# A change to a kernel

A Trainium2 kernel in raw Bass. Each change is traced through the code before it is run; then its result is given, and at the end why.

## The inputs

From the reference program:

~~~python
D_MODEL = 2048
BATCH = 1
SEQ = 512
DEPTH = 1
GRID_W = 64
ROPE_THETA = 10000.0
Q_BLOCK = 128
RMS_EPS = 1e-6
MLA_HEADS = 8
MLA_Q_RANK = 512
MLA_KV_RANK = 256
MLA_NOPE_DIM = 128
MLA_ROPE_DIM = 64
MLA_V_DIM = 128
GQA_HEADS = 8
GQA_KV_HEADS = 2
GQA_HEAD_DIM = 128
GQA_GROUP = GQA_HEADS // GQA_KV_HEADS
N_EXPERTS = 16
EC_CAPACITY = 2
EXPERT_FF = 1024
IN_WIDTHS = (
    MLA_Q_RANK,
    MLA_KV_RANK,
    MLA_ROPE_DIM,
    GQA_HEADS * GQA_HEAD_DIM,
    GQA_KV_HEADS * GQA_HEAD_DIM,
    GQA_KV_HEADS * GQA_HEAD_DIM,
    D_MODEL,
    D_MODEL,
)
IN_COLS = sum(IN_WIDTHS)
IN_SPLITS = tuple(int(s) for s in np.cumsum(IN_WIDTHS)[:-1])
kernel_name = "hybrid_mla_gqa_axial_ec_moe_encoder"
_drawn_inputs = setup_inputs
def setup_inputs(seed: int = 0) -> dict:
    key = jax.random.key(seed)
    ks = jax.random.split(key, 24)
    f32 = jnp.float32
    L = DEPTH
    def w(k, shape, fan_in):
        return jax.random.normal(k, shape, f32) * (fan_in ** -0.5)
    def gain(k, shape):
        return 1.0 + 0.02 * jax.random.normal(k, shape, f32)
    return {
        "x": jax.random.normal(ks[0], (BATCH, SEQ, D_MODEL), f32),
        "c": jax.random.normal(ks[1], (BATCH, D_MODEL), f32),
        "w_ada": w(ks[2], (L, D_MODEL, 6 * D_MODEL), D_MODEL),
        "b_ada": 0.02 * jax.random.normal(ks[3], (L, 6 * D_MODEL), f32),
        "g_mix": gain(ks[4], (L, D_MODEL)),
        "w_in": w(ks[5], (L, D_MODEL, IN_COLS), D_MODEL),
        "g_cq": gain(ks[6], (L, MLA_Q_RANK)),
        "g_ckv": gain(ks[7], (L, MLA_KV_RANK)),
        "w_uq": w(ks[8], (L, MLA_Q_RANK, MLA_HEADS * (MLA_NOPE_DIM + MLA_ROPE_DIM)), MLA_Q_RANK),
        "w_ukv": w(ks[9], (L, MLA_KV_RANK, MLA_HEADS * (MLA_NOPE_DIM + MLA_V_DIM)), MLA_KV_RANK),
        "g_qn": gain(ks[10], (L, GQA_HEAD_DIM)),
        "g_kn": gain(ks[11], (L, GQA_HEAD_DIM)),
        "w_br_a": w(ks[12], (L, MLA_HEADS * MLA_V_DIM, D_MODEL), MLA_HEADS * MLA_V_DIM),
        "w_br_b": w(ks[13], (L, GQA_HEADS * GQA_HEAD_DIM, D_MODEL), GQA_HEADS * GQA_HEAD_DIM),
        "w_out": w(ks[14], (L, D_MODEL, D_MODEL), D_MODEL),
        "g_ffn": gain(ks[15], (L, D_MODEL)),
        "w_router": w(ks[16], (L, D_MODEL, N_EXPERTS), D_MODEL),
        "w_e_gate": w(ks[17], (L, N_EXPERTS, D_MODEL, EXPERT_FF), D_MODEL),
        "w_e_up": w(ks[18], (L, N_EXPERTS, D_MODEL, EXPERT_FF), D_MODEL),
        "w_e_down": w(ks[19], (L, N_EXPERTS, EXPERT_FF, D_MODEL), EXPERT_FF),
        "g_final": gain(ks[20], (D_MODEL,)),
    }
def setup_inputs(seed=0):
    import zlib
    import numpy as np
    out = dict(_drawn_inputs(seed))
    spreads = {}
    factors = {'g_mix': 6.085,
     'g_cq': 8.0,
     'g_ckv': 8.0,
     'g_qn': 8.0,
     'g_kn': 7.905,
     'g_ffn': 2.917,
     'g_final': 2.875}
    for name, (base, spread) in spreads.items():
        noise = np.random.default_rng([zlib.crc32(name.encode()), seed]).standard_normal(out[name].shape)
        drawn = base * np.exp(spread * noise) if base else spread * noise
        out[name] = __import__('jax').numpy.asarray(drawn.astype(out[name].dtype))
    for name, factor in factors.items():
        out[name] = (out[name] * factor).astype(out[name].dtype)
    return out
~~~

## The kernel

This version passes the check below. Parts that the changes do not touch are left out, as marked.

~~~python
import math
from contextlib import ExitStack
import numpy as np
import concourse.bass as bass
from concourse import mybir
P = 128
D = 2048
S = 512
T = S // P
KD = D // P
QR, KVR, ROPE, DH = 512, 256, 64, 128
HM, HG, KVG = 8, 8, 2
# ... lines 13 to 16 left out
W = 512
EPS = 1e-6
# ... lines 19 to 21 left out
ADA_W, NADA = 1024, 4
ADA_BLOCKS = 6 * D // ADA_W
ADA_FIRST = 4
AHEAD = 5
ADA_AT = [(0, 1), (2, 3, 4), (5, 6, 7), (8, 9), (10, 11), (12, 13), (14, 15), ()]
# ... lines 27 to 33 stand in the diff
N_EXP = N_OUT + 32
G_Z, G_GATE = 0, 20
# ... lines 36 to 40 left out
QUERY = [8, 9, 10, 11, 13, 14, 15, 16]
ROWS = 4
KG = KD // ROWS
DJ = ROWS // 2
STEPS = KD // 2
# ... lines 46 to 51 stand in the diff
    half = ROPE // 2
    freqs = (np.float32(10000.0) ** (-np.arange(half, dtype=np.float32) / np.float32(half))).astype(np.float32)
# ... lines 54 to 59 left out
    cc, sc = tables(t % 64)
# ... lines 61 to 73 left out
def encoder_block(nc, x, c, w_ada, b_ada, g_mix, w_in, g_cq, g_ckv, w_uq, w_ukv, g_qn, g_kn,
# ... lines 75 to 79 left out
    x_v = x[0].rearrange("(t p) d -> p t d", p=P)
    out_v = out[0].rearrange("(t p) d -> p t d", p=P)
    w_ada_v = w_ada[0].rearrange("(k p) n -> p k n", p=P)
# ... lines 83 to 95 left out
    with ctx:
        KB = 1024
# ... lines 98 to 106 left out
        def at(region, offset, name, shape, dt=F32):
            size = 4 * math.prod(shape[1:])
            assert offset + size <= sizes[region], (name, offset, size)
            return nc.alloc_sbuf_tensor_at(name, shape, dt, offset=base[region] + offset)
# ... lines 111 to 113 left out
        ada_tile = at("ada", 0, "ada_tile", [P, NADA, ADA_W])
        ada_acc = at("ada", 16 * KB, "ada_acc", [P, ADA_W])
        ada_cols = at("A", 70 * KB, "ada_cols", [P, ADA_W])
        sil32 = at("ada", 16 * KB, "sil32", [P, KD, 32])
        zeros = at("ada", 18 * KB, "zeros", [P, W])
        sh_tile = at("B", 13 * KB, "sh_tile", [P, 4, ADA_W])
        sh_tiles = [sh_tile[:, i, :] for i in range(4)] + [ada_tile[:, i, :] for i in range(NADA)]
        sh_acc = [at("B", (29 + 4 * i) * KB, f"sh_acc{i}", [P, ADA_W]) for i in range(2)]
        sc_rows = at("B", 0, "sc_rows", [P, W])
# ... lines 123 to 140 left out
        first_scale = at("A", 0, "first_scale", [P, 8, ADA_W])
# ... lines 142 to 167 left out
        res = [at("A", 8 * i * KB, f"res{i}", [P, D]) for i in (0, 1, 6, 7)]
        def in_ring(c):
            return c - sum(o < c for o in ONCE)
        def expert_slot(p, c):
            if not (isinstance(p, int) and p == 0):
                return (c + 8) % NSLOT
            return NSLOT + ONCE.index(c) if c in ONCE else in_ring(c) % NSLOT
        def expert_full(p, c):
# ... lines 176 to 182 stand in the diff
        def wide_full(p, m):
            n = wide_slot(m)
            count = 16 * USES * p + 16 * ((m + 4) // 6)
            return [(e_full[2 * n + i], count) for i in range(2 if n == 5 else 1)]
# ... lines 187 to 189 left out
        x_sb = at("B", 0, "x_sb", [P, T, D])
        zc = at("B", 0, "zc", [P, T, LAT])
# ... lines 192 to 233 left out
        def small(name, shape, dt=F32):
            o = small_at[0]
            small_at[0] += (4 * math.prod(shape[1:]) + 31) // 32 * 32
            return at("small", o, name, shape, dt)
        ident = small("ident", [P, P])
        iota = small("iota", [P, 64])
        qtab = small("qtab", [P, S])
# ... lines 241 to 247 stand in the diff
        rstd = small("rstd", [P, 16])
        unused = small("unused", [P, 1])
        ssq2 = small("ssq2", [P, T, 4])
        zssq = small("zssq", [P, 16, T])
        zr = small("zr", [P, 16, T])
        eps_c = small("eps_c", [P, 1])
        nmax = small("nmax", [P, 2, 8])
        rsum = small("rsum", [P, 2, 8])
        aff = small("aff", [P, T, 2 * NE])
        fold4 = small("fold4", [P, NE])
        slots = small("slots", [P, T, NE + 2])
# ... lines 259 to 265 stand in the diff
        def sem(name):
            return ctx.enter_context(nc.semaphore(name))
# ... lines 268 to 274 stand in the diff
        ada_done, ada_col_done, ada_col_ready = sem("ada_done"), sem("ada_col_done"), sem("ada_col_ready")
        act_seq, dve_seq = sem("act_seq"), sem("dve_seq")
        a1_ready = sem("a1_ready")
        std_ready, rstd_ready, xn_ready = sem("std_ready"), sem("rstd_ready"), sem("xn_ready")
        xT_done, xT_act, xT_dve = sem("xT_done"), sem("xT_act"), sem("xT_dve")
        h32_ready, hT_hi_ready, hT_lo_ready = sem("h32_ready"), sem("hT_hi_ready"), sem("hT_lo_ready")
        sh_full = [sem(f"sh_full{i}") for i in range(4)]
        sc_used, sc_rows_ready, sc_col_done, sh_done = sem("sc_used"), sem("sc_rows_ready"), sem("sc_col_done"), sem("sh_done")
# ... lines 283 to 305 left out
        once_full = [sem(f"once_full{i}") for i in range(len(ONCE))]
# ... lines 307 to 312 left out
        scat_done, scat_added = sem("scat_done"), sem("scat_added")
# ... lines 314 to 332 stand in the diff
            if i in (KEYS0, KEYS1):
# ... lines 334 to 346 left out
        def _(sp):
            def load_chunk(n, c, src):
                sp.wait_ge(lo_ready, n + 1)
                width = src.shape[2]
                sp.dma_start(stage[:, c % NSTAGE, :, 0:width], src).then_inc(stage_full[c % NSTAGE], 16)
# ... lines 352 to 385 stand in the diff
                    i, full, _ = shift_slot(m)
                    sp.dma_start(sh_tiles[i], w_ada_v[:, m % KD, ADA_W * (m // KD):ADA_W * (m // KD + 1)]).then_inc(full, 16)
            def load_latent(n):
                c8, col, width = n // 2, QR * (n % 2), (QR, KVW)[n % 2]
                load_chunk(N_Z + n, n, w_in_v[:, 2 * c8:2 * c8 + 2, col:col + width])
# ... lines 391 to 418 stand in the diff
                load_gqa(24 + c8)
                half, u = c8 // 4, c8 % 4
                if c8 < NCOR:
                    sp.wait_ge(hT_lo_ready, 2 * KD)
# ... lines 423 to 443 left out
            def load_tables():
                sp.wait_ge(cor_added, 8)
                for dst, a, b in ((rope_kc, C_KC, C_KS), (rope_ks, C_KS, C_GC)):
                    sp.dma_start(dst[:, :, :], consts[:, a:b].rearrange("p (t f) -> p t f", t=T)).then_inc(tab_in, 16)
                for dst, a, b in ((rope_gc, C_GC, C_GS), (rope_gs, C_GS, C_GS + 256)):
                    sp.dma_start(dst[:, :, :, :], consts[:, a:b].rearrange("p (t h f) -> p t h f", t=T, h=2)).then_inc(tab_in, 16)
# ... lines 450 to 474 left out
            sp.wait_ge(ada_done, NADA + KD * (ADA_BLOCKS - ADA_FIRST))
# ... lines 476 to 497 left out
            sp.dma_start(w_rt[:, :, :].rearrange("p (k j) n -> p k j n", j=ROWS), w_router_v).then_inc(wr_in, 16)
            sp.dma_start(tri[:, :], consts[:, C_TRI:C_END]).then_inc(wr_in, 16)
            for t in range(T):
                sp.wait_ge(m_lo, min(KD, 4 * t + 7))
                sp.dma_start(x1[:, t, :], x_v[:, t, :]).then_inc(x1_in, 16)
# ... lines 503 to 505 left out
            def load_first_chunk(c):
                stage_of, step, e = c // (2 * STEPS), c % (2 * STEPS) // 2, c % 2
                src = (w_gate_v, w_up_v, w_down_v)[stage_of][step // 2][:, e:e + 1, step % 2 * 4 * W:(step % 2 + 1) * 4 * W]
                slot = e_slot[expert_slot(0, c)]
                sp.dma_start(slot[:, :, :].rearrange("p j n -> p (j n)").unsqueeze(1), src).then_inc(expert_full(0, c)[0], 16)
            def load_wide_chunk(p, m):
                stage_of, g, e = m // (2 * KG), m % (2 * KG) // 2, m % 2
                src = (w_gate_v, w_up_v, w_down_v)[stage_of][g][:, ds(2 * p + e, 1), :]
                n = wide_slot(m)
                if n < 5:
                    sp.dma_start(e_wide[n][:, :].unsqueeze(1), src).then_inc(e_full[2 * n], 16)
                else:
                    for i in range(2):
                        slot = e_slot[2 * n + i][:, :, :].rearrange("p j n -> p (j n)").unsqueeze(1)
                        sp.dma_start(slot, src[:, :, i * 4 * W:(i + 1) * 4 * W]).then_inc(e_full[2 * n + i], 16)
            def load_last_chunk(c):
# ... lines 522 to 524 left out
                if step < STEPS // 2:
                    rows = slice(step % 2 * 2, step % 2 * 2 + 2)
                    dst, src = slot[:, :, :], w_down_last_v[step // 2, expert, :, rows, 0:2 * W]
                else:
                    jd, u = 2 + (step - STEPS // 2) // 2, step % 2
                    dst = slot[:, :, :].rearrange("p j (i n) -> p (j i) n", n=W)
                    src = w_down_last_v[u, expert, :, :, jd * W:(jd + 1) * W]
                sp.dma_start(dst, src).then_inc(last_full(c)[0], 16)
# ... lines 533 to 572 left out
        @block.tensor
# ... lines 574 to 585 stand in the diff
                for i in range(8):
                    at_col = (8 // ROWS * (i % ROWS) + i // ROWS if by_rows else i) * P
                    piece = (ada_cols if by_rows else ada_acc)[:, at_col:at_col + P]
                    last = mm(bank[7][:, i:i + 1], piece, ones[:, 0:1], start=True, stop=True)
# ... lines 590 to 592 left out
            def later_columns(r, by_rows=False):
                ada_columns(r - 2, ada_done, KD * (r - ADA_FIRST + 1) + NADA, by_rows=by_rows)
            def dense_block(n0, g0, chunks, k0, act_hi, act_lo, weights_stationary, ready=None, ready_from=0, before=None, free_from=None, end_at=None):
                for cc in range(chunks):
# ... lines 597 to 602 left out
                    for b in range(4):
# ... lines 604 to 606 left out
                        for i, (a, w) in enumerate(passes):
                            if b == 0 and i == 2:
                                pe.wait_ge(lo_ready, n0 + cc + 1 + NSTAGE)
                            for kk in range(2):
                                first = cc == 0 and i == 0 and kk == 0
                                end = cc == (end_at or chunks) - 1 and i == 2 and kk == 1
                                k = 2 * cc + kk + k0
                                if weights_stationary:
                                    last = mm(bank[b][:, :], w[:, s, kk, b * P:(b + 1) * P], a[:, k, :], start=first, stop=end)
                                else:
                                    last = mm(bank[b][:, :], a[:, k, b * P:(b + 1) * P], w[:, s, kk, :], start=first, stop=end)
                        if b == 3:
# ... lines 619 to 647 stand in the diff
                        parts = [(bank[4 + b][:, 0:KVW], 0, KVW)]
# ... lines 649 to 655 stand in the diff
                            end = cc == 7 and i == 2 and kk == 1 and not (second and b < 2)
                            for acc, w0, w1 in parts:
                                last = mm(acc, a[:, 2 * cc + kk, b * P:(b + 1) * P], w[:, s, kk, w0:w1], start=first, stop=end)
                    if b == 3:
                        last.then_inc(chunk_used, 1)
                    elif cc == 7:
                        last.then_inc(acc_done, 1)
            for t in range(T):
                pe.wait_ge(xn_ready, t + 1)
                for i in range(4):
                    if t:
                        pe.wait_ge((xT_act, xT_dve)[i // 2], 2 * (t - 1) + i % 2 + 1)
                    for kk in range(4):
# ... lines 669 to 697 stand in the diff
                    shift_columns(1)
# ... lines 699 to 708 left out
            def correction_rows(cc):
                if cc == 0:
                    pe.wait_ge(cor_rows_ready, 2)
                    for half, b in ((0, 6), (1, 4)):
                        mm(bank[b][:, 0:HALF], ones[:, :], cor_rows[:, half, :], start=True, stop=True).then_inc(cor_done, 1)
# ... lines 714 to 815 left out
            def times_v(a, kt):
# ... lines 817 to 823 left out
                mm(bank[4][:, :], v, pT[:, kt % 2, :], start=kt == 0, stop=kt == 3).then_inc(pv_done, 1)
# ... lines 825 to 1159 left out
            for t in range(T):
                pe.wait_ge(scat_added, 16 * (PAIRS - 1) + 8 + t + 1)
                mm(bank[4 + t][:, :], selT[:, t * P:(t + 1) * P].bitcast(F32), y32[3][:, :], start=True, stop=True).then_inc(scat_done, 1)
        @block.scalar
        def _(act):
            A = nc.scalar.activation
            def hi(n, c, width=W):
                act.wait_ge(stage_full[c % NSTAGE], 2 * (n - c % NSTAGE) + 16)
                act.wait_ge(chunk_used, n + 1)
                A(w_hi[:, c % NSPLIT, :, 0:width], stage[:, c % NSTAGE, :, 0:width], ACT.Copy).then_inc(hi_ready, 1)
# ... lines 1170 to 1177 stand in the diff
                    act.wait_ge(xT_done, 4 * t + i + 1)
                    A(xT[:, 4 * i:4 * i + 4, t * P:(t + 1) * P], bank[i][:, :].rearrange("p (k q) -> p k q", k=4), ACT.Copy).then_inc(xT_act, 1)
            for t in range(T):
                act.wait_ge(x_in[t], 16)
                if t:
                    act.wait_ge(act_seq, t)
                A(junk[:, :], x_sb[:, t, :], ACT.Square, accum_out=ssq[:, t:t + 1]).then_inc(act_seq, 1)
                act.wait_ge(act_seq, t + 1)
                A(rstd[:, t:t + 1], ssq[:, t:t + 1], ACT.Sqrt, bias=eps_c[:, :], scale=1.0 / D).then_inc(std_ready, 1)
# ... lines 1187 to 1198 stand in the diff
                act.wait_ge(hT_lo_ready, k + 1)
                A(xT[:, k, :], xT[:, k, :], ACT.Identity, scale=a1[:, k:k + 1], bias=modcol[:, k:k + 1]).then_inc(h32_ready, 1)
                act.wait_ge(h32_ready, k + 1)
                act.wait_ge(chunk_used, N_Z + k // 2 * 2 + 2 + NSPLIT)
# ... lines 1203 to 1216 stand in the diff
                wait_bank(act, 0, b, N_Z + 15)
                A(zc[:, b, 0:QR], bank[b][:, :], ACT.Copy).then_inc(acc_free, 1)
# ... lines 1219 to 1227 left out
            def latent_squares(col, size, stat, first):
                for t in range(T):
                    act.wait_ge(act_seq, first + t)
                    A(zjunk[:, 0:size], zc[:, t, col:col + size], ACT.Square, accum_out=zssq[:, stat, t:t + 1]).then_inc(act_seq, 1)
# ... lines 1232 to 1260 left out
            def item_hi(i):
                dst, _, gain = transposition(i)
                act.wait_ge(pro_done, i + 1)
                src = bank[5 if i > QUERY[0] else 4 + i % 2][:, :]
                if gain is None:
                    A(dst, src, ACT.Copy).then_inc(pro_hi, 1)
                else:
                    A(dst, src, ACT.Copy, scale=gain).then_inc(pro_hi, 1)
# ... lines 1269 to 1282 left out
            def gate_block(j, first, last_block=False):
                for cc in range(2, 8):
# ... lines 1285 to 1294 left out
                    if first and cc == 6:
# ... lines 1296 to 1298 left out
                        A(zr[:, 13, :], zssq[:, 13, :], ACT.Sqrt, bias=eps_c[:, :], scale=1.0 / KVR).then_inc(zstd_ready, 1)
                for b in range(4):
                    wait_bank(act, G_GATE // 4 + j, b, N_GATE + 8 + 8 * j)
                    act.wait_ge(sig_out[b], 16 * j + 16)
                    A(sig[:, b, :], bank[b][:, :], ACT.Sigmoid).then_inc(acc_free, 1)
# ... lines 1304 to 1420 left out
            A(rstd[:, 8:12], ssq[:, 4:8], ACT.Sqrt, bias=eps_c[:, :], scale=1.0 / D).then_inc(std2_ready, 1)
# ... lines 1422 to 1462 left out
            def final_std(t):
                act.wait_ge(std3_ready, t + 1)
                A(ssq[:, 12 + t:13 + t], ssq[:, 8 + t:9 + t], ACT.Sqrt, bias=eps_c[:, :], scale=1.0 / D).then_inc(rstd3_ready, 1)
            def act_pair(p, first, last_pair):
# ... lines 1467 to 1473 left out
                for j in range(2):
                    A(sg[:, j, :], bank[j][:, :], ACT.Sigmoid).then_inc(sgm_ready, 1)
# ... lines 1476 to 1504 left out
        def _(dve):
            V = nc.vector
            seq = [0]
            def link(ins):
                seq[0] += 1
                ins.then_inc(dve_seq, 1)
                dve.wait_ge(dve_seq, seq[0])
            def lo(n, c, width=W):
                dve.wait_ge(hi_ready, n + 1)
                V.tensor_tensor(w_lo[:, c % NSPLIT, :, 0:width], stage[:, c % NSTAGE, :, 0:width],
                                w_hi[:, c % NSPLIT, :, 0:width].bitcast(F32), ALU.subtract).then_inc(lo_ready, 1)
            dve.sem_inc(lo_ready, NSTAGE)
            dve.sem_inc(ada_done, NADA)
# ... lines 1518 to 1521 left out
            V.memset(ones[:, :], 1.0)
# ... lines 1523 to 1541 stand in the diff
                    V.tensor_copy(xT[:, 4 * i:4 * i + 4, t * P:(t + 1) * P], bank[i][:, :].rearrange("p (k q) -> p k q", k=4)).then_inc(xT_dve, 1)
            for t in range(T):
                dve.wait_ge(std_ready, t + 1)
                V.reciprocal(rstd[:, 4 + t:5 + t], rstd[:, t:t + 1]).then_inc(rstd_ready, 1)
                dve.wait_ge(rstd_ready, t + 1)
# ... lines 1547 to 1552 stand in the diff
                    m = shift_count[0]
                    shift_count[0] += 1
                    half, k = m // KD, m % KD
                    i, full, count = shift_slot(m)
                    dve.wait_ge(full, count)
                    if k == 0:
                        V.tensor_scalar(sh_acc[half][:, :], sh_tiles[i], siluc[:, 0:1], None, ALU.mult).then_inc(sh_done, 1)
                    else:
                        dve.wait_ge(sh_done, m)
                        V.scalar_tensor_tensor(sh_acc[half][:, :], sh_tiles[i], siluc[:, k:k + 1], sh_acc[half][:, :],
                                               ALU.mult, ALU.add).then_inc(sh_done, 1)
            shift_count = [0]
            def ada_step(k, r, by_rows=False):
                m = KD * (r - ADA_FIRST) + k
                dve.wait_ge(ada_full[k % NADA], 16 * (SC_USES + 4 * (r - ADA_FIRST) + k // NADA + 1))
                if k == 0:
                    dve.wait_ge(ada_col_done, r - 1)
                    V.tensor_scalar(ada_acc[:, :], ada_tile[:, 0, :], siluc[:, 0:1], None, ALU.mult).then_inc(ada_done, 1)
                else:
                    dve.wait_ge(ada_done, m + NADA)
                    out_acc, tile, acc = ada_acc[:, :], ada_tile[:, k % NADA, :], ada_acc[:, :]
                    if by_rows and k == KD - 1:
                        out_acc = ada_cols[:, :].rearrange("q (j m) -> q m j", j=ROWS)
                        tile, acc = [a.rearrange("q (m j) -> q m j", j=ROWS) for a in (tile, acc)]
                    V.scalar_tensor_tensor(out_acc, tile, siluc[:, k:k + 1], acc, ALU.mult, ALU.add).then_inc(ada_done, 1)
# ... lines 1578 to 1595 stand in the diff
                for k in range(first, end):
                    dve.wait_ge(hT_hi_ready, KD + k + 1)
                    V.tensor_tensor(hT_lo[:, k, :], xT[:, k, :], hT_hi[:, k, :].bitcast(F32), ALU.subtract).then_inc(hT_lo_ready, 1)
# ... lines 1599 to 1624 stand in the diff
            lo(N_Z + 16, 0)
            lo(N_Z + 17, 1)
            shifted_lo(2, 4)
            shift_steps(4)
            lo(N_Z + 18, 2)
            shifted_lo(4, 6)
            shift_steps(5)
# ... lines 1632 to 1639 left out
            dve.wait_ge(hT_lo_ready, 2 * KD)
            V.memset(sh32[:, :, :], 0.0).then_inc(sh32_ready, 1)
            dve.wait_ge(sh32_ready, 1)
            V.tensor_copy(sh32[:, :, 0:1], modcol[:, 0:KD].unsqueeze(2)).then_inc(sh32_ready, 1)
# ... lines 1644 to 1648 left out
            def add_correction(half):
                dve.wait_ge(cor_done, half + 1)
                for t in range(T):
                    part = zc[:, t, HALF * half:HALF * (half + 1)]
                    V.tensor_tensor(part, part, bank[(6, 4)[half]][:, 0:HALF], ALU.add).then_inc(cor_added, 1)
# ... lines 1654 to 1704 left out
            def item_lo(i):
                _, dst, gain = transposition(i)
                hi_part = transposition(i)[0].bitcast(F32)
                src = bank[5 if i > QUERY[0] else 4 + i % 2][:, :]
                dve.wait_ge(pro_hi, i + 1)
                if gain is None:
                    V.tensor_tensor(dst, src, hi_part, ALU.subtract).then_inc(pro_ready, 1)
                else:
                    V.scalar_tensor_tensor(dst, src, gain, hi_part, ALU.mult, ALU.subtract).then_inc(pro_ready, 1)
# ... lines 1714 to 1931 left out
            src = affT[:, :]
            for i in range(CAP // 8):
                link(V.max(top[:, 8 * i:8 * i + 8], src))
                if i < CAP // 8 - 1:
                    link(V.match_replace(work[:, i % 2, :], top[:, 8 * i:8 * i + 8], src, -1.0))
                    src = work[:, i % 2, :]
# ... lines 1938 to 2048 left out
        def _(pool):
# ... lines 2050 to 2076 left out
~~~

## The check

Each version is built for the chip and then run in the instruction-level simulator with its race detector on. The run must end, and the outputs must be finite and agree with the reference within bounds. A version can fail by a data race, a semaphore race, a deadlock, NaN or inf, wrong values, a read of memory that it has not written, or a refusal by the build. The simulator fills memory that was never written with NaN and refuses most reads of bytes that still belong to an earlier tile.

## Change 1, to the kernel above

~~~diff
--- before.py
+++ after.py
@@ -27,7 +27,7 @@
 KVW = KVR + ROPE
 HALF = (QR + KVW) // 2
 NCOR = 3
-SC_USES = 24 // NADA + 2
+SC_USES = 20 // NADA + 2
 N_Z, N_GATE = 0, 40
 N_BR = N_GATE + 64
 N_OUT = N_BR + 32
@@ -46,6 +46,7 @@
 EC, NSLOT = 6 * STEPS, 12
 USES = EC // NSLOT
 ONCE = (15, 45, 46, 47)
+SCALES = ((0, 2), (2, 2), (4, 4), (8, 4), (12, 4))
 C_ID, C_FOLD, C_IOTA, C_QTAB = 0, 128, 192, 256
 C_KC, C_KS, C_GC, C_GS, C_TRI, C_END = 768, 896, 1024, 1280, 1536, 1664
 def shape_constants():
@@ -176,7 +177,7 @@
             if not (isinstance(p, int) and p == 0):
                 return e_full[expert_slot(p, c)], 16 * USES * p + 16 * ((c + 8) // NSLOT)
             if c in ONCE:
-                return once_full[ONCE.index(c)], 16
+                return once_full[ONCE.index(c)], 32
             return e_full[expert_slot(p, c)], 16 * (in_ring(c) // NSLOT) + 16
         def wide_slot(m):
             return (m + 4) % 6
@@ -241,7 +242,7 @@
         ones = small("ones", [P, P])
         modcol = small("modcol", [P, 96])
         bcol = small("bcol", [P, 96])
-        pcol = small("pcol", [P, 54])
+        pcol = small("pcol", [P, 38])
         siluc = small("siluc", [P, 16])
         a1 = small("a1", [P, KD])
         ssq = small("ssq", [P, 16])
@@ -259,7 +260,8 @@
         lmx = small("lmx", [P, 8])
         val = small("val", [P, 1])
         limit = small("limit", [32, 2])
-        prow = at("B", 32 * KB, "prow", [54, P])
+        prow = at("B", 32 * KB, "prow", [38, P])
+        crow = at("B", 36 * KB, "crow", [16, P])
         brow = at("B", 32 * KB + 512, "brow", [96, P])
         ffn_rows = at("B", 33 * KB, "ffn_rows", [3 * KG, P, ROWS])
         bank = [ctx.enter_context(nc.psum_tensor(f"bank{i}", [P, W], F32)) for i in range(8)]
@@ -268,7 +270,7 @@
         stage_full = [sem(f"stage_full{i}") for i in range(NSTAGE)]
         hi_ready, lo_ready, chunk_used = sem("hi_ready"), sem("lo_ready"), sem("chunk_used")
         acc_done, acc_free = sem("acc_done"), sem("acc_free")
-        consts_in, rows_in = sem("consts_in"), sem("rows_in")
+        consts_in, rows_in, c_in = sem("consts_in"), sem("rows_in"), sem("c_in")
         x_in = [sem(f"x_in{t}") for t in range(T)]
         cols_done, cols_ready, sigc_ready, siluc_ready = sem("cols_done"), sem("cols_ready"), sem("sigc_ready"), sem("siluc_ready")
         ada_full = [sem(f"ada_full{i}") for i in range(NADA)]
@@ -314,19 +316,23 @@
         std3_ready, rstd3_ready, res_ready = sem("std3_ready"), sem("rstd3_ready"), sem("res_ready")
         stored = sem("stored")
         def scale_slot(m):
+            if m < 4:
+                return first_scale[:, m, :], once_full[m], 16
             if m < 8:
-                return first_scale[:, m, :], sh_full[m // 2], 32
-            return ada_tile[:, m % NADA, :], ada_full[m % NADA], 16 * ((m - 8) // NADA) + 16
+                return first_scale[:, m, :], x_in[m - 4], 32
+            if 12 <= m < 16:
+                return first_scale[:, m - 8, :], x_in[m - 12], 48
+            return ada_tile[:, m % NADA, :], ada_full[m % NADA], 16 if m < 12 else 16 * ((m - 16) // NADA) + 32
         def shift_slot(m):
             if m < KD:
-                return m % 4, sh_full[m % 4], 16 * (m // 4) + 48
+                return m % 4, sh_full[m % 4], 16 * (m // 4) + 16
             turn, i = (m - KD) // 8, (m - KD) % 8
             if i < 4:
-                return i, sh_full[i], 16 * (KD // 4 + turn) + 48
-            return i, ada_full[i - 4], 16 * (SC_USES - 2 + turn) + 16
+                return 4 + i, ada_full[i], 16 * (SC_USES - 2 + turn) + 16
+            return i - 4, sh_full[i - 4], 16 * (KD // 4 + turn) + 16
         def transposition(i):
             if i < 6:
-                gain = pcol[:, 48 + i:49 + i]
+                gain = pcol[:, 32 + i:33 + i]
                 return (cqT_hi[:, i, :], cqT_lo[:, i, :], gain) if i < 4 else (ckvT_hi[:, i - 4, :], ckvT_lo[:, i - 4, :], gain)
             if i == 6:
                 return krT_hi[:, :], krT_lo[:, :], None
@@ -352,34 +358,37 @@
             def load_ada(m, k, r):
                 sp.wait_ge(ada_done, m + 1)
                 sp.dma_start(ada_tile[:, k % NADA, :], w_ada_v[:, k, ds(r * ADA_W, ADA_W)]).then_inc(ada_full[k % NADA], 16)
-            for row, n, src in ((32, 16, c[0]), (0, 16, g_mix[0]), (16, 16, g_ffn[0]), (48, 4, g_cq[0]), (52, 2, g_ckv[0])):
+            for t in range(T):
+                sp.dma_start(x_sb[:, t, :], x_v[:, t, :]).then_inc(x_in[t], 16)
+            for row, n, src in ((0, 16, g_mix[0]), (16, 16, g_ffn[0]), (32, 4, g_cq[0]), (36, 2, g_ckv[0])):
                 sp.dma_start(prow[row:row + n, :], src.rearrange("(k p) -> k p", p=P)).then_inc(rows_in, 16)
             sp.dma_start(brow[:, :], b_ada[0].rearrange("(k p) -> k p", p=P)).then_inc(rows_in, 16)
             sp.dma_start(ffn_rows[0:KG, :, :], g_ffn[0].rearrange("(k p j) -> k p j", p=P, j=ROWS)).then_inc(rows_in, 16)
             sp.dma_start(ffn_rows[KG:3 * KG, :, :], b_ada[0, 3 * D:5 * D].rearrange("(k p j) -> k p j", p=P, j=ROWS)).then_inc(rows_in, 16)
-            sp.dma_start(ident[:, :], consts[:, C_ID:C_FOLD]).then_inc(rows_in, 16)
-            for t in range(T):
-                sp.dma_start(x_sb[:, t, :], x_v[:, t, :]).then_inc(x_in[t], 16)
             sc_count, sh_count = [0], [0]
             def load_scale(n):
                 for _ in range(n):
                     m = sc_count[0]
                     sc_count[0] += 1
-                    if m >= 8 + NADA:
+                    if m >= 20:
                         sp.wait_ge(sc_used, m - NADA + 1)
-                    k, col = 2 * (m % 8), D + W * (m // 8)
+                    elif m >= 12:
+                        sp.wait_ge(sc_used, m - 8 + 1)
+                    elif 4 <= m < 8:
+                        sp.wait_ge(x_in[m - 4], 16)
+                    ks = 4 if m < 8 else 2
+                    k, col = (4 * (m % 4), D + W // 2 * (m // 4)) if m < 8 else (2 * (m % 8), D + W * (m // 8))
                     tile, full, _ = scale_slot(m)
-                    sp.dma_start(tile.rearrange("p (k n) -> p k n", k=2), w_ada_v[:, k:k + 2, col:col + W]).then_inc(full, 16)
+                    sp.dma_start(tile.rearrange("p (k n) -> p k n", k=ks), w_ada_v[:, k:k + ks, col:col + ADA_W // ks]).then_inc(full, 16)
             def load_shift(n):
                 for _ in range(n):
                     m = sh_count[0]
                     sh_count[0] += 1
                     if m == 0:
                         sp.wait_ge(xT_done, 16)
-                        sp.wait_ge(sc_used, 8)
-                    if m >= KD + 8:
+                    if m >= KD + 4:
                         sp.wait_ge(sh_done, m - 7)
-                    elif m >= KD + 4:
+                    elif m >= KD:
                         sp.wait_ge(sc_used, 32)
                     elif m >= 4:
                         sp.wait_ge(sh_done, m - 3)
@@ -391,28 +400,34 @@
             def load_gqa(n):
                 j, c8 = (n - 16) // 8, n % 8
                 load_chunk(N_Z + n, n, w_in_v[:, 2 * c8:2 * c8 + 2, LAT + W * j:LAT + W * (j + 1)])
-            load_scale(8)
+            load_scale(4)
             load_latent(0)
             load_latent(1)
+            load_scale(6)
+            load_latent(2)
+            load_scale(2)
+            load_latent(3)
+            load_scale(4)
+            load_latent(4)
+            load_latent(5)
             for dst, a, b in ((iota, C_IOTA, C_QTAB), (qtab, C_QTAB, C_KC)):
                 sp.dma_start(dst[:, :], consts[:, a:b]).then_inc(consts_in, 16)
-            for q in range(1, 4):
+            for n, shifts in ((6, (1, 3, 0, 1)), (10, (2, 2, 0, 2))):
+                load_scale(4)
+                load_latent(n)
+                load_shift(shifts[0])
                 load_scale(2)
-                load_latent(4 * q - 2)
-                load_shift(1)
+                load_latent(n + 1)
+                load_shift(shifts[1])
                 load_scale(2)
-                load_latent(4 * q - 1)
-                load_shift(1)
-                load_scale(4)
-                load_latent(4 * q)
-                load_shift(1)
-                load_latent(4 * q + 1)
-                load_shift(2)
+                load_latent(n + 2)
+                load_shift(shifts[2])
+                load_latent(n + 3)
+                load_shift(shifts[3])
             load_latent(14)
-            load_shift(2)
             load_latent(15)
-            load_shift(3)
-            for n, shifts in ((16, 3), (17, 3), (18, 3), (19, 3), (20, 0), (21, 0), (22, 0), (23, 0)):
+            load_shift(5)
+            for n, shifts in ((16, 4), (17, 4), (18, 4), (19, 4), (20, 0), (21, 0), (22, 0), (23, 0)):
                 load_gqa(n)
                 load_shift(shifts)
             for c8 in range(8):
@@ -574,12 +589,15 @@
         def _(pe):
             mm = nc.tensor.matmul
             pe.sem_inc(chunk_used, NSPLIT)
-            pe.wait_ge(rows_in, 16 * 9)
-            nc.tensor.transpose(bank[5][:, 0:54], prow[:, :], ident[0:54, 0:54])
-            nc.tensor.transpose(bank[5][:, 64:160], brow[:, :], ident[0:96, 0:96])
-            for j in range(ROWS):
-                last = nc.tensor.transpose(bank[5][:, 160 + 3 * KG * j:160 + 3 * KG * (j + 1)], ffn_rows[:, :, j], ident[0:3 * KG, 0:3 * KG])
-            last.then_inc(cols_done, 1)
+            pe.wait_ge(c_in, 32)
+            nc.tensor.transpose(bank[4][:, 0:16], crow[:, :], ident[0:16, 0:16]).then_inc(cols_done, 1)
+            def row_columns():
+                pe.wait_ge(rows_in, 16 * 7)
+                nc.tensor.transpose(bank[5][:, 0:38], prow[:, :], ident[0:38, 0:38])
+                nc.tensor.transpose(bank[5][:, 64:160], brow[:, :], ident[0:96, 0:96])
+                for j in range(ROWS):
+                    last = nc.tensor.transpose(bank[5][:, 160 + 3 * KG * j:160 + 3 * KG * (j + 1)], ffn_rows[:, :, j], ident[0:3 * KG, 0:3 * KG])
+                last.then_inc(cols_done, 1)
             def ada_columns(i, done, count, ada_acc=ada_acc, by_rows=False):
                 pe.wait_ge(done, count)
                 pe.wait_ge(ada_col_ready, i + 1)
@@ -619,29 +637,35 @@
                             last.then_inc(chunk_used, 1)
                         elif cc == (end_at or chunks) - 1:
                             last.then_inc(acc_done, 1)
+            def scale_half(h, u):
+                if h == 0 and u == 0:
+                    pe.wait_ge(siluc_ready, 3)
+                tile, full, count = scale_slot(4 * h + u)
+                pe.wait_ge(full, count)
+                for j in range(4):
+                    last = mm(bank[6 + h][32 * j:32 * j + 32, 0:W // 2], sil32[:, 4 * u + j, :], tile[:, j * (W // 2):(j + 1) * (W // 2)],
+                              start=u == 0, stop=u == 3)
+                last.then_inc(sc_used, 1)
             def scale_unit(q, u):
                 m = 8 * q + 2 * u
-                if u == 0:
-                    pe.wait_ge(siluc_ready, 2)
                 for j in range(4):
                     tile, full, count = scale_slot(m + j // 2)
                     if j % 2 == 0:
                         pe.wait_ge(full, count)
                     last = mm(bank[7][32 * j:32 * j + 32, :], sil32[:, 4 * u + j, :], tile[:, j % 2 * W:(j % 2 + 1) * W], start=u == 0, stop=u == 3)
                 last.then_inc(sc_used, 2)
-            def scale_columns(q):
-                pe.wait_ge(sc_rows_ready, q + 1)
-                for i in range(4):
-                    last = mm(bank[7][:, i:i + 1], sc_rows[:, i * P:(i + 1) * P], ones[:, 0:1], start=True, stop=True)
+            def scale_columns(r):
+                pe.wait_ge(sc_rows_ready, r + 1)
+                for i in range(SCALES[r][1]):
+                    last = mm(bank[7 if r else 6][:, i:i + 1], sc_rows[:, i * P:(i + 1) * P], ones[:, 0:1], start=True, stop=True)
                 last.then_inc(sc_col_done, 1)
             def latent_chunk(n, between):
                 cc, second = n // 2, n % 2
-                pe.wait_ge(hT_lo_ready, 2 * cc + 2)
+                pe.wait_ge(hT_hi_ready, 2 * cc + 2)
                 pe.wait_ge(hi_ready, N_Z + n + 1)
                 s = n % NSPLIT
                 for b in range(4):
-                    if b == 2:
-                        between()
+                    between(n, b)
                     if not second:
                         parts = [(bank[b][:, :], 0, W)]
                     elif b < 3:
@@ -649,7 +673,9 @@
                     else:
                         parts = [(bank[4][:, KVW:W], 0, W - KVW), (bank[5][:, KVW:2 * KVW + KVW - W], W - KVW, KVW)]
                     for i, (a, w) in enumerate([(hT_hi, w_hi), (hT_lo, w_hi), (hT_hi, w_lo)]):
-                        if b == 0 and i == 2:
+                        if b == 0 and i == 1:
+                            pe.wait_ge(hT_lo_ready, 2 * cc + 2)
+                        elif b == 0 and i == 2:
                             pe.wait_ge(lo_ready, N_Z + n + 1 + NSTAGE)
                         for kk in range(2):
                             first = cc == 0 and i == 0 and kk == 0 and not (second and b != 2)
@@ -669,29 +695,38 @@
                         k = 4 * i + kk
                         last = nc.tensor.transpose(bank[i][:, kk * P:(kk + 1) * P], x_sb[:, t, k * P:(k + 1) * P], ident[:, :])
                     last.then_inc(xT_done, 1)
-                if t == 0:
-                    pe.wait_ge(cols_ready, 4)
-                    for b in (4, 5):
-                        mm(bank[b][:, :], ident[:, :], zeros[:, :], start=True, stop=False)
+                    if t == 3 and i == 1:
+                        scale_half(0, 3)
+                if t == 1:
+                    row_columns()
                 if t == 2:
-                    scale_unit(0, 0)
-            for u in range(1, 4):
-                scale_unit(0, u)
+                    for u in range(3):
+                        scale_half(0, u)
             scale_columns(0)
-            for _ in range(2):
-                mm(bank[6][:, :], ident[:, :], zeros[:, :], start=True, stop=True)
+            pe.wait_ge(cols_ready, 4)
+            for b in (4, 5):
+                mm(bank[b][:, :], ident[:, :], zeros[:, :], start=True, stop=False)
+            def between(n, b):
+                q, u = n // 4, n % 4
+                if (n, b) == (1, 0):
+                    for v in range(4):
+                        scale_half(1, v)
+                elif (n, b) == (1, 2):
+                    scale_columns(1)
+                elif (n, b) in ((2, 0), (2, 2), (2, 3), (3, 0)):
+                    scale_unit(1, ((2, 0), (2, 2), (2, 3), (3, 0)).index((n, b)))
+                elif (n, b) == (3, 2):
+                    scale_columns(2)
+                elif q in (1, 2) and u < 3 and b == 2:
+                    for v in ((0,), (1,), (2, 3))[u]:
+                        scale_unit(q + 1, v)
             for n in range(16):
-                q, u = n // 4, n % 4
                 if n == 8:
                     pe.wait_ge(consts_in, 16 * 2)
-                if q < 3 and u == 3:
-                    scale_columns(q + 1)
-                if n == 14:
+                if n in (7, 11):
+                    scale_columns(n // 4 + 2)
+                if n == 15:
                     shift_columns(0)
-                def between():
-                    if q < 3:
-                        for v in ((0,), (1,), (2, 3), ())[u]:
-                            scale_unit(q + 1, v)
                 latent_chunk(n, between)
             def shift_ahead(cc):
                 if cc == 3:
@@ -1170,8 +1205,11 @@
             def load_table(function):
                 A(unused[:, :], ones[:, 0:1], function)
             act.sem_inc(acc_free, 4)
-            act.wait_ge(cols_ready, 2)
-            A(siluc[:, :], pcol[:, 32:48], ACT.Sigmoid).then_inc(sigc_ready, 1)
+            act.dma_start(ident[:, :], consts[:, C_ID:C_FOLD]).then_inc(c_in, 16)
+            act.dma_start(crow[:, :], c[0].rearrange("(k p) -> k p", p=P)).then_inc(c_in, 16)
+            act.wait_ge(cols_done, 1)
+            A(siluc[:, :], bank[4][:, 0:16], ACT.Sigmoid).then_inc(sigc_ready, 1)
+            act.wait_ge(siluc_ready, 1)
             load_table(ACT.Sqrt)
             def transposed_x(t):
                 for i in range(2):
@@ -1187,12 +1225,12 @@
                 if t:
                     transposed_x(t - 1)
             transposed_x(T - 1)
-            def scaled_hi(q):
-                act.wait_ge(a1_ready, q + 1)
-                if q == 0:
+            def scaled_hi(r):
+                act.wait_ge(a1_ready, r + 1)
+                if r == 0:
                     act.wait_ge(xT_act, 8)
                     act.wait_ge(xT_dve, 8)
-                for k in range(4 * q, 4 * q + 4):
+                for k in range(SCALES[r][0], sum(SCALES[r])):
                     A(hT_hi[:, k, :], xT[:, k, :], ACT.Copy, scale=a1[:, k:k + 1]).then_inc(hT_hi_ready, 1)
             def shifted_hi(k):
                 act.wait_ge(ada_col_ready, 2 + k // 8)
@@ -1203,14 +1241,12 @@
                 A(hT_hi[:, k, :], xT[:, k, :], ACT.Copy).then_inc(hT_hi_ready, 1)
             def latent_hi(n):
                 hi(N_Z + n, n, (QR, KVW)[n % 2])
-            latent_hi(0)
-            latent_hi(1)
-            for q in range(4):
-                scaled_hi(q)
-                if q:
-                    latent_hi(4 * q + 1)
-                for n in range(4 * q + 2, min(4 * q + 5, 16)):
+            for r, (first, end) in enumerate(((0, 1), (1, 3), (3, 5), (5, 9), (9, 13))):
+                for n in range(first, end):
                     latent_hi(n)
+                scaled_hi(r)
+            for n in range(13, 16):
+                latent_hi(n)
             shifted_hi(0)
             shifted_hi(1)
             for b in range(4):
@@ -1523,19 +1559,20 @@
             V.memset(sil32[:, :, :], 0.0)
             V.memset(zeros[:, :], 0.0)
             V.memset(aff[:, :, NE:2 * NE], 0.0)
-            V.memset(eps_c[:, :], EPS)
-            dve.wait_ge(cols_done, 1)
-            V.tensor_copy(pcol[:, :], bank[5][:, 0:54]).then_inc(cols_ready, 1)
-            V.tensor_copy(bcol[:, :], bank[5][:, 64:160]).then_inc(cols_ready, 1)
-            dve.wait_ge(cols_ready, 2)
-            ffn_cols = bank[5][:, 160:160 + 3 * KD].rearrange("p (j s k) -> p s k j", j=ROWS, s=3)
-            V.tensor_copy(pcol[:, 16:32].rearrange("p (k j) -> p k j", j=ROWS), ffn_cols[:, 0, :, :]).then_inc(cols_ready, 1)
-            V.tensor_copy(bcol[:, 48:80].rearrange("p (s k j) -> p s k j", s=2, j=ROWS), ffn_cols[:, 1:3, :, :]).then_inc(cols_ready, 1)
-            dve.wait_ge(cols_ready, 4)
+            V.memset(eps_c[:, :], EPS).then_inc(siluc_ready, 1)
             dve.wait_ge(sigc_ready, 1)
-            V.tensor_tensor(siluc[:, :], siluc[:, :], pcol[:, 32:48], ALU.mult).then_inc(siluc_ready, 1)
-            dve.wait_ge(siluc_ready, 1)
+            V.tensor_tensor(siluc[:, :], siluc[:, :], bank[4][:, 0:16], ALU.mult).then_inc(siluc_ready, 1)
+            dve.wait_ge(siluc_ready, 2)
             V.tensor_copy(sil32[:, :, 0:1], siluc[:, :].unsqueeze(2)).then_inc(siluc_ready, 1)
+            def columns():
+                dve.wait_ge(cols_done, 2)
+                V.tensor_copy(pcol[:, :], bank[5][:, 0:38]).then_inc(cols_ready, 1)
+                V.tensor_copy(bcol[:, :], bank[5][:, 64:160]).then_inc(cols_ready, 1)
+                dve.wait_ge(cols_ready, 2)
+                ffn_cols = bank[5][:, 160:160 + 3 * KD].rearrange("p (j s k) -> p s k j", j=ROWS, s=3)
+                V.tensor_copy(pcol[:, 16:32].rearrange("p (k j) -> p k j", j=ROWS), ffn_cols[:, 0, :, :]).then_inc(cols_ready, 1)
+                V.tensor_copy(bcol[:, 48:80].rearrange("p (s k j) -> p s k j", s=2, j=ROWS), ffn_cols[:, 1:3, :, :]).then_inc(cols_ready, 1)
+                dve.wait_ge(cols_ready, 4)
             def transposed_x(t):
                 for i in range(2, 4):
                     dve.wait_ge(xT_done, 4 * t + i + 1)
@@ -1547,6 +1584,8 @@
                 V.tensor_scalar(x_sb[:, t, :], x_sb[:, t, :], rstd[:, 4 + t:5 + t], None, ALU.mult).then_inc(xn_ready, 1)
                 if t:
                     transposed_x(t - 1)
+                if t == 2:
+                    columns()
             transposed_x(T - 1)
             def shift_steps(n):
                 for _ in range(n):
@@ -1578,18 +1617,20 @@
             def ada_finish(i, r):
                 dve.wait_ge(ada_col_done, i + 2)
                 V.tensor_tensor(modcol[:, ds(8 * r, 8)], bank[7][:, 0:8], bcol[:, ds(8 * r, 8)], ALU.add).then_inc(ada_col_ready, 1)
-            def scale_rows(q):
-                dve.wait_ge(sc_used, 8 * q + 8)
-                V.tensor_copy(sc_rows[:, :], bank[7][:, :]).then_inc(sc_rows_ready, 1)
-            def scale_quarter(q):
-                dve.wait_ge(sc_col_done, q + 1)
-                k = 4 * q
-                link(V.scalar_tensor_tensor(modcol[:, 16 + k:20 + k], bank[7][:, 0:4], 1.0, bcol[:, 16 + k:20 + k], ALU.add, ALU.add))
-                V.tensor_tensor(a1[:, k:k + 4], modcol[:, 16 + k:20 + k], pcol[:, k:k + 4], ALU.mult).then_inc(a1_ready, 1)
-            def scaled_lo(q):
-                for k in range(4 * q, 4 * q + 4):
+            def scale_rows(r):
+                dve.wait_ge(sc_used, 2 * sum(SCALES[r]))
+                width = P * SCALES[r][1]
+                V.tensor_copy(sc_rows[:, 0:width], bank[7 if r else 6][:, 0:width]).then_inc(sc_rows_ready, 1)
+            def scale_part(r):
+                dve.wait_ge(sc_col_done, r + 1)
+                k, n = SCALES[r]
+                link(V.scalar_tensor_tensor(modcol[:, 16 + k:16 + k + n], bank[7 if r else 6][:, 0:n], 1.0, bcol[:, 16 + k:16 + k + n],
+                                            ALU.add, ALU.add))
+                V.tensor_tensor(a1[:, k:k + n], modcol[:, 16 + k:16 + k + n], pcol[:, k:k + n], ALU.mult).then_inc(a1_ready, 1)
+            def scaled_lo(r):
+                for k in range(SCALES[r][0], sum(SCALES[r])):
                     dve.wait_ge(hT_hi_ready, k + 1)
-                    dve.wait_ge(a1_ready, q + 1)
+                    dve.wait_ge(a1_ready, r + 1)
                     V.scalar_tensor_tensor(hT_lo[:, k, :], xT[:, k, :], a1[:, k:k + 1], hT_hi[:, k, :].bitcast(F32),
                                            ALU.mult, ALU.subtract).then_inc(hT_lo_ready, 1)
             def shifted_lo(first, end):
@@ -1599,26 +1640,32 @@
             def latent_lo(n):
                 lo(N_Z + n, n, (QR, KVW)[n % 2])
             scale_rows(0)
+            scale_part(0)
+            scaled_lo(0)
             latent_lo(0)
-            scale_quarter(0)
             latent_lo(1)
-            scaled_lo(0)
-            for q in range(3):
-                shift_steps(1)
-                latent_lo(4 * q + 2)
-                shift_steps(1)
-                latent_lo(4 * q + 3)
-                shift_steps(1)
-                scale_rows(q + 1)
-                latent_lo(4 * q + 4)
-                scale_quarter(q + 1)
-                scaled_lo(q + 1)
-                shift_steps(2)
-                latent_lo(4 * q + 5)
+            scale_rows(1)
+            scale_part(1)
+            scaled_lo(1)
+            latent_lo(2)
+            latent_lo(3)
+            for r, n, steps in ((2, 4, (0, 0, 1, 2)), (3, 8, (0, 3, 2, 1))):
+                scale_rows(r)
+                latent_lo(n)
+                scale_part(r)
+                scaled_lo(r)
+                shift_steps(steps[0])
+                for i in range(1, 4):
+                    latent_lo(n + i)
+                    shift_steps(steps[i])
+            scale_rows(4)
+            latent_lo(12)
+            scale_part(4)
+            scaled_lo(4)
             shift_steps(2)
-            latent_lo(14)
-            shift_steps(3)
-            latent_lo(15)
+            for n in range(13, 16):
+                latent_lo(n)
+                shift_steps(3)
             ada_finish(0, 0)
             shifted_lo(0, 2)
             shift_steps(3)
~~~

### Trace

1. The hunks in order.
- `SC_USES` goes from 8 to 7, and `SCALES` is new.
- `once_full` waits go from 16 to 32.
- `pcol` and `prow` shrink from 54 to 38, `crow` is new at B 36 KB, and so is the semaphore `c_in`.
- `scale_slot` and `shift_slot` are remapped over `once_full`, `x_in`, `ada_full` and `sh_full`. The gain columns move to 32.
- SP: x is loaded first, `ident` and c leave SP, the waits in `load_scale` and `load_shift` change, and the load order is rewritten.
- PE: `crow` is transposed into bank 4 and `row_columns` into bank 5. `scale_half` writes banks 6 and 7, `scale_columns(r)` goes by parts, `between(n, b)` is new, the hT_lo wait is later, and the bank 6 zero matmuls are gone.
- ACT: two DMAs, a sigmoid from bank 4, and a new hi order.
- DVE: `siluc_ready` runs 1 to 3, `columns()` moves to t == 2, and the rows, part and lo order is new.

2. Start-up. ACT sends `ident` and `crow`, each adding 16, and PE waits `c_in` 32. The transpose raises `cols_done` to 1, ACT takes the sigmoid, and DVE multiplies after `sigc_ready` with one PSUM input. The eps memset gives `siluc_ready` 1, the product 2 and the sil32 copy 3. Is `ones` written before ACT's `load_table`? ACT waits `siluc_ready` 1, raised by a memset queued after it, and VectorE is a strict FIFO. `dve.wait_ge(siluc_ready, 2)` orders the sil32 copy after its memset. PE waits 3 before it reads sil32.

3. `rows_in`: four prow loads, brow and two ffn loads make 7, and the wait is 16 * 7. The prow rows are 0..15, 16..31, 32..35 and 36..37, so g_cq and g_ckv sit at `pcol[:, 32 + i]`. `crow` takes 36 to 36.5 KB of B and ffn_rows ends at 35 KB. `sh_acc1` covers 33 to 37 KB and is first written at shift m = 16, long after `cols_done` 2.

4. Banks 4 and 5. Can the zero matmuls overwrite columns not yet read? PE waits `cols_ready` 4, which is DVE's last bank 5 read. The bank 4 reads precede `siluc_ready` 2. DVE's `columns()` at t == 2 needs `cols_done` 2, which PE raises at the end of t = 1 with no wait on DVE's t = 3. No cycle.

5. Scale loads.
- m 0..3: first_scale 0..3, `once_full` 16.
- m 4..7: slots 4..7, `x_in` 32, issued only after `x_in` is 16. ACT's wait of 16 therefore cannot be met by a mixture of two DMAs.
- m 8..11: ada_tile, 16.
- m 12..15: slots 4..7 again, `x_in` 48. m = 12 waits `sc_used` 5, which is the half that read m = 4.
- m = 16 waits 9, and unit (1,0), which read m = 8 and 9, lifts 8 to 10. m = 19 waits 12, raised by unit (1,1).
- m = 20 waits 17, and unit (2,0) gives 18. m = 31 waits 28, which unit (3,1) gives.

ada_full counts are 16, then 32, 48, 64, 80 for m 16..31. That is five uses, and SC_USES - 2 = 5.

6. Shift loads. m < 16 counts 16 to 64 on `sh_full`. m 16..19 takes ada tiles at 16 * 5 + 16 = 96 after `sc_used` 32, the last scale read. m = 20 takes sh_tile 0 at 80 after `sh_done` 13, which is m = 12's read. m = 24 is at 112 after 17, and m = 28 at 96 after 21. ada_step then expects 128, which is 7 earlier uses plus one. The removed `sc_used` 8 wait guarded shared `sh_full` counts that scale loads no longer use. The x_sb bytes under sh_tile are guarded by `xT_done` 16. The expert wait of 32 on `once_full` matches one earlier use.

7. Scale values. For m < 8, k = 4 * (m % 4) and col = D + 256 * (m // 4), four rows of 256. `scale_half` pairs sil32 4u + j with them. For m >= 8 the column offset D + 512 * (m // 8) serves q = 1..3. DVE waits `sc_used` 4, 8, 16, 24, 32, and the parts start at columns 0, 2, 4, 8 and 12 of a1, and at 16 + k in modcol. All agree.

8. Bank 6. Scale part 0 is read by DVE before `a1_ready` 1. Chunk 1's b == 2 accumulator is bank 6, with start true there. Could it overtake the read? `latent_chunk` waits `hT_hi_ready` 2, which follows a1. The dropped zero matmuls fed no accumulation seen here, because `first` is true for b == 2.

9. Bank 7. Halves (1, 0..3) run at chunk 1, b 0. DVE copies at 8, and `scale_columns(1)` waits `sc_rows_ready` 2. Unit (1,0) at (2,0) follows `hT_hi_ready` 4, hence part 1's read. Unit (2,0) in chunk 4 follows 6, and unit (3,0) in chunk 8 follows 10. Part 4's read precedes 14, ahead of `shift_columns(0)`. sc_rows is rewritten only after `sc_col_done` r + 1. Its first write overlaps x_sb, but DVE's last `transposed_x` waited `xT_done` 16.

10. Does the new order deadlock? `2 * (n - c % NSTAGE) + 16` implies NSTAGE = 8, so SP can run well ahead. NSPLIT is not printed; a slot count of 2 is taken as tight.
- First: DVE lo(0), lo(1), then `sc_used` 8 needs chunk 0 and hi(1). Both precede it.
- Part 1 needs columns at (1,2), which need lo(1).
- hi(4) before `scaled_hi(2)` needs chunk 2, which uses m 8..13, loaded after `sc_used` 6.
- Middle: part 3 needs `sc_used` 24 at chunk 6. m 22 and 23 wait 19 and 20, from chunk 5. hi(8) needs chunk 6, which does not need part 3.
- Last: `sc_used` 32 at chunk 10, `scale_columns(4)` before chunk 11, hi(12) needs chunk 10.

Nothing closes a loop.

11. Shift steps: 3 by lo(7), 9 by lo(11), 11 after part 4, then 14, 17, 20. Loads: 5, 11, 16, 32. Step 3 was loaded before latent(8), m = 4 waits `sh_done` 1, and m = 8 waits 5. `shift_columns(0)` before chunk 15 needs 16 steps, reached after lo(14). The old total was also 20.

12. The hT_lo wait moved inside the chunk. Pass i = 0 reads only hT_hi and w_hi. The wait stands at b 0, i 1, before the first hT_lo read.

13. first_scale slots 4..7 (A 16 to 32 KB) now live into chunk 3. Other tenants of those bytes are in left-out lines, and no verdict can rest on them. The same holds for any other `c` name inside the ACT function.

14. Weighing. No fault was found. The riskiest new access is chunk 1's write to bank 6 after DVE's scale reads, closed by `pe.wait_ge(hT_hi_ready, 2 * cc + 2)`. The first_scale reuse is closed by `sp.wait_ge(sc_used, m - 8 + 1)`. The forecast is that the version passes, with the unseen region A layout as the remaining doubt.

Verdict before the run: it passes the check (chance of passing: 82 in 100).

### Result

The version passed the check. It also gave the right result on a Trainium2 chip.

## Why change 1 passed

A near version failed with a data race:

~~~text
RaceCondition: Single-core race (core 0)
READ(ones_212) without proper synchronization with prior op WRITE(ones_212) which is DVE instruction #1, but this READ is only synchronized with DVE instructions through #0.
Prior Instruction I-9765 : DVE Memset out=[dt.float32@ones_212_set:[[128, 128], [1, 128]]] mode=Const constant=1065353216 
Current Instruction I-8122 : ACT Activation out=[dt.float32@unused_220_set:[[1, 128], [1, 1]]] in=[dt.float32@ones_212_set:[[128, 128], [1, 1]], 0, 1, 0] func=ActivationFunctionType.Sqrt 
~~~

From that version to this one:

~~~diff
--- before.py
+++ after.py
@@ -640,5 +640,5 @@
             def scale_half(h, u):
                 if h == 0 and u == 0:
-                    pe.wait_ge(siluc_ready, 2)
+                    pe.wait_ge(siluc_ready, 3)
                 tile, full, count = scale_slot(4 * h + u)
                 pe.wait_ge(full, count)
@@ -1210,4 +1210,5 @@
             act.wait_ge(cols_done, 1)
             A(siluc[:, :], bank[4][:, 0:16], ACT.Sigmoid).then_inc(sigc_ready, 1)
+            act.wait_ge(siluc_ready, 1)
             load_table(ACT.Sqrt)
             def transposed_x(t):
@@ -1559,8 +1560,8 @@
             V.memset(zeros[:, :], 0.0)
             V.memset(aff[:, :, NE:2 * NE], 0.0)
-            V.memset(eps_c[:, :], EPS)
+            V.memset(eps_c[:, :], EPS).then_inc(siluc_ready, 1)
             dve.wait_ge(sigc_ready, 1)
             V.tensor_tensor(siluc[:, :], siluc[:, :], bank[4][:, 0:16], ALU.mult).then_inc(siluc_ready, 1)
-            dve.wait_ge(siluc_ready, 1)
+            dve.wait_ge(siluc_ready, 2)
             V.tensor_copy(sil32[:, :, 0:1], siluc[:, :].unsqueeze(2)).then_inc(siluc_ready, 1)
             def columns():
~~~

The easiest place to break is ACT's `load_table(ACT.Sqrt)`, which reads `ones[:, 0:1]`, written by DVE's first memset. Before the change, `act.wait_ge(cols_ready, 2)` covered that read, because the DVE copies that raise `cols_ready` are queued behind the memsets. Now ACT reads c's columns straight from bank 4 and waits only `cols_done` 1, which PE raises after ACT's own DMAs. No DVE work lies on that path.

The near version ran exactly so. Its message names DVE Memset I-9765 writing `ones_212` and ACT Activation I-8122 reading it into `unused_220`, synchronized with DVE only through #0. The rule comes from the message: a cross-engine read needs a wait that covers the writer.

Here `V.memset(eps_c[:, :], EPS).then_inc(siluc_ready, 1)` follows the `ones` memset in DVE's strict FIFO queue (the Trainium skill, PSUM page), and ACT has `act.wait_ge(siluc_ready, 1)` before the table load. The other waits move up by one: DVE waits 2 before the `sil32` copy, and PE waits 3 before it reads `sil32`. A PE wait left at 2 would not by itself cover that copy, though PE's earlier `xn_ready` wait does (not run).

A stale `ones` value would reach only `unused`. By the code, the near version also left ACT's first `bias=eps_c[:, :]` read without a wait on DVE, and that value enters the root mean square; the increment on the `eps_c` memset orders both reads. The near version's chip result is not run.

The trace in hindsight. The forecast was right. Step 2 decided it: it asked whether `ones` is written before `load_table` and closed that with `siluc_ready` 1 and the later memset, then followed counts 2 and 3 to their waits. Step 2 did not name `eps_c`, which the same wait covers. Step 10 assumed NSPLIT is 2, its line being left out, and step 13 left the other tenants of `first_scale`'s bytes open; the pass shows no race or deadlock there in the simulator, and the right chip result agrees. Step 14 called the bank 6 write the riskiest access, while the near version's run shows that the `ones` read had lost its order.

To carry over. When an engine's early wait is replaced because its operand now comes from elsewhere, list every other buffer the old wait covered, down to a dummy table-load operand. When the repair adds an increment to an existing semaphore, recount each wait on it.
